# A change to a kernel

A Trainium2 kernel in raw Bass. Each change is traced through the code before it is run; then its result is given, and at the end why.

## The inputs

From the reference program:

~~~python
D_MODEL = 1024
BATCH = 1
SEQ = 128
DEPTH = 2
DEC_BATCH = 1
DEC_SEQ = 512
PAST_LEN = 128
GRID_W = 64
HEAD_DIM = 64
A_HEADS = 6
A_KV = 2
A_GRP = A_HEADS // A_KV
C_HEADS = 6
C_KV = 2
C_GRP = C_HEADS // C_KV
B_GROUPS = 4
B_GROUP_CH = 64
B_WIDTH = B_GROUPS * B_GROUP_CH
A_Q = A_HEADS * HEAD_DIM
A_KVW = A_KV * HEAD_DIM
C_Q = C_HEADS * HEAD_DIM
C_KVW = C_KV * HEAD_DIM
N_BRANCH = 3
WINDOW = 128
BLOCK = 128
CHUNK = 128
N_EXPERTS = 16
EXPERT_FF = 1024
CAP_FACTOR = 2
ROPE_THETA = 10000.0
ROPE_FREQS = HEAD_DIM // 4
EPS = 1e-6
SPLIT_SIZES = (A_Q, A_KVW, A_KVW, B_WIDTH, B_WIDTH, C_Q, C_KVW, C_KVW, N_BRANCH * D_MODEL)
SPLIT_IDX = tuple(int(i) for i in np.cumsum(SPLIT_SIZES)[:-1])
IN_WIDTH = sum(SPLIT_SIZES)
kernel_name = 'hybrid_diffusion_prefix_step'
_drawn_inputs = setup_inputs
def setup_inputs(seed: int = 0) -> dict:
    key = jax.random.key(seed)
    ks = iter(jax.random.split(key, 40))
    def nrm(shape, scale=1.0):
        return jax.random.normal(next(ks), shape, jnp.float32) * scale
    def gain(shape):
        return 1.0 + nrm(shape, 0.02)
    D, E, F = D_MODEL, N_EXPERTS, EXPERT_FF
    return {
        'x_prompt': nrm((BATCH, SEQ, D)),
        'x_sample': nrm((DEC_BATCH, DEC_SEQ, D)),
        'cache_a_k': nrm((DEC_BATCH, DEPTH, PAST_LEN, A_KV, HEAD_DIM)),
        'cache_a_v': nrm((DEC_BATCH, DEPTH, PAST_LEN, A_KV, HEAD_DIM)),
        'cache_c_k': nrm((DEC_BATCH, DEPTH, PAST_LEN, C_KV, HEAD_DIM)),
        'cache_c_v': nrm((DEC_BATCH, DEPTH, PAST_LEN, C_KV, HEAD_DIM)),
        'c': nrm((DEC_BATCH, D)),
        'c_ctx': nrm((D,)),
        'norm1_g': gain((DEPTH, D)),
        'w_mod': nrm((DEPTH, D, 6 * D), 0.5 * D ** -0.5),
        'b_mod': nrm((DEPTH, 6 * D), 0.01),
        'w_in': nrm((DEPTH, D, IN_WIDTH), D ** -0.5),
        'a_q_norm': gain((DEPTH, HEAD_DIM)),
        'a_k_norm': gain((DEPTH, HEAD_DIM)),
        'a_sink': nrm((DEPTH, A_HEADS), 0.5),
        'b_v_norm': gain((DEPTH, B_WIDTH)),
        'b_ws': nrm((DEPTH, B_GROUPS, CHUNK, CHUNK), CHUNK ** -0.5),
        'b_bs': gain((DEPTH, B_GROUPS, CHUNK)),
        'c_q_norm': gain((DEPTH, HEAD_DIM)),
        'c_k_norm': gain((DEPTH, HEAD_DIM)),
        'w_a_o': nrm((DEPTH, A_Q, D), A_Q ** -0.5),
        'w_b_o': nrm((DEPTH, B_WIDTH, D), B_WIDTH ** -0.5),
        'w_c_o': nrm((DEPTH, C_Q, D), C_Q ** -0.5),
        'w_out': nrm((DEPTH, D, D), D ** -0.5),
        'norm2_g': gain((DEPTH, D)),
        'w_router': nrm((DEPTH, D, E), D ** -0.5),
        'b_router': nrm((DEPTH, E), 0.01),
        'w_gate': nrm((DEPTH, E, D, F), D ** -0.5),
        'w_up': nrm((DEPTH, E, D, F), D ** -0.5),
        'w_down': nrm((DEPTH, E, F, D), F ** -0.5),
    }
def setup_inputs(seed=0):
    import zlib
    import numpy as np
    out = dict(_drawn_inputs(seed))
    spreads = {}
    factors = {'cache_a_k': 5.161,
     'cache_a_v': 4.39,
     'cache_c_k': 7.808,
     'cache_c_v': 7.114,
     'norm1_g': 2.931,
     'b_mod': 3.751,
     'a_q_norm': 8.0,
     'a_k_norm': 2.729,
     'a_sink': 8.0,
     'b_v_norm': 8.0,
     'b_bs': 8.0,
     'c_q_norm': 8.0,
     'c_k_norm': 2.906,
     'norm2_g': 6.106,
     'b_router': 8.0}
    for name, (base, spread) in spreads.items():
        noise = np.random.default_rng([zlib.crc32(name.encode()), seed]).standard_normal(out[name].shape)
        drawn = base * np.exp(spread * noise) if base else spread * noise
        out[name] = jnp.asarray(drawn.astype(out[name].dtype))
    for name, factor in factors.items():
        out[name] = (out[name] * factor).astype(out[name].dtype)
    return out
~~~

## The kernel

This version passes the check below. Parts that the changes do not touch are left out, as marked.

~~~python
from contextlib import ExitStack
import concourse.bass as bass
from concourse import mybir
D = 1024
KB = D // 128
NS = 4
NT = NS + 1
DEPTH = 2
HD = 64
QKV = 1792
AQ, AK, AV, BU, BV, CQ, CK, CV = 0, 384, 512, 640, 896, 1152, 1536, 1664
MOD1, MOD2 = 4, 8
# ... lines 13 to 16 left out
E = 16
PAIRS = E // 2
CS, CP = 64, 16
CE = CS + CP
UB = 4
UNITS_E = 2 * 6 * E
# ... lines 23 to 77 left out
def pair(j):
    n, g = divmod(j, 3)
    br, t = divmod(n, NT)
    if t == NS:
        blocks = [NS]
    elif br == 0:
        blocks = [b for b in (t - 1, t, t + 1) if 0 <= b < NS] + [NT]
    else:
        blocks = list(range(NS)) + [NT]
# ... lines 87 to 95 left out
for t in range(NT):
    put(2 + t, 0, "kc", t)
    put(4 + t, 1, "mlp", t)
    put(5 + t, 1, "mix", t)
for n, (j, gap) in enumerate([(6, 2), (7, 2), (8, 2), (9, 2)] + [(j, gap) for j in range(10, 15) for gap in range(3)] +
                             [(15, 0)]):
    put(j, gap, "proj", n)
LAGGED = lambda s: [x for o in range(20) for x in ([("gate", 20 * s + o)] + ([("proj", 20 * s + o - 1)] if o else []))] + \
    [("proj", 20 * s + 19)]
for n, (kind, i) in enumerate(LAGGED(1)):
    put(15 + (n + 1) // 3, (n + 1) % 3, kind, i)
TAIL = LAGGED(2)
put(NP, 0, *TAIL.pop(0))
put(NP, 1, *TAIL.pop(0))
SIDE_ORDER = [("ws", 0), ("ck", 0)] + [("ka", t) for t in range(NT)] + \
    [x for step in FILL for gap in step for x in gap if x[0] != "gate"] + [x for x in TAIL if x[0] != "gate"]
SIDE = {x: i for i, x in enumerate(SIDE_ORDER)}
NSIDE = len(SIDE_ORDER)
def build(nc, A, outs, scratch):
    f32 = mybir.dt.float32
    u32 = mybir.dt.uint32
    ALU = mybir.AluOpType
    ACT = mybir.ActivationFunctionType
    AX = mybir.AxisListType
    y_all, new_a_k, new_a_v, new_c_k, new_c_v = outs
    xs_d, xn_d, g_d = scratch
    x_out = [xs_d] * (DEPTH - 1) + [y_all]
    ctx = ExitStack()
    with ctx:
        def sb(name, shape, dt=f32):
            return ctx.enter_context(nc.sbuf_tensor(name, shape, dt))
        def sem(name):
            return ctx.enter_context(nc.semaphore(name))
        f32r = mybir.dt.float32r
        with ExitStack() as place:
            ringL = place.enter_context(nc.sbuf_tensor("ringL", [128, RING, KB, 512], f32r))
        ring = sb("ring", [128, RING, KB, 512])
        with ExitStack() as place:
            HTL = place.enter_context(nc.sbuf_tensor("HTL", [128, NT, KB, 128], f32r))
        X = sb("X", [128, NT * D])
        EP = sb("EP", [128, 4 * 640])
        x = X[:, :].rearrange("p (t d) -> p t d", t=NT)
        prob = EP[:, 0:1280].rearrange("p (b n) -> p b n", b=2)
        probT = EP[:, 1280:2560].rearrange("p (b n) -> p b n", b=2)
        sqa = EP[:, 0:NT * 512].rearrange("p (t n) -> p t n", t=NT)
        sqv = EP[:, 0:NT * 256].rearrange("p (t n) -> p t n", t=NT)
        hm = EP[:, 0:2 * D].rearrange("p (b n) -> p b n", b=2)
        upd = EP[:, 0:256]
        junk2 = EP[:, 1024:2048]
        eo = EP[:, 0:2 * D].rearrange("p (b d) -> p b d", b=2)
        aff = EP[:, 0:NT * E].rearrange("p (t e) -> p t e", t=NT)
        slots = EP[0:48, 128:384].rearrange("p (a n) -> p a n", a=2)
        topv = EP[0:48, 640:704]
        slotT = EP[:, 704:800].rearrange("p (a e) -> p a e", a=2)
        rmax = EP[:, 832:837]
        rsum = EP[:, 840:845]
        rrec = EP[:, 848:853]
        affT = EP[0:48, 1024:1536]
        affT2 = EP[0:48, 1536:2048]
        ident = sb("ident", [128, 128])
        mask = sb("mask", [128, 2, 128])
        rope = sb("rope", [128, 2, NT, HD])
        gain = sb("gain", [128, 2, 2, HD])
        vgain = sb("vgain", [128, 256])
        wsT = sb("wsT", [128, 4, 128])
        cacheV = sb("cacheV", [128, 2, 128])
        condT = sb("condT", [128, KB, 32])
        condT2 = sb("condT2", [128, KB, 32])
        fold = sb("fold", [128, 32])
        mcol1 = sb("mcol1", [128, DEPTH, 3 * KB])
        modraw = sb("modraw", [128, 4 * KB])
        modcol = sb("modcol", [128, 2, KB, 2])
        bs = sb("bs", [128, 4])
        sink = sb("sink", [128, 6])
        nsink = sb("nsink", [128, 6])
        brt = sb("brt", [128, E])
# ... lines 172 to 177 stand in the diff
        st100 = sb("st100", [128, NT, 20])
        rs100 = sb("rs100", [128, NT, 20])
        mx = sb("mx", [128, 2, 2])
        nm = sb("nm", [128, 2, 2])
        eb = sb("eb", [128, 2, 2])
        sm = sb("sm", [128, 2, 2])
        es = sb("es", [128, 2, 2])
        den = sb("den", [128, 2])
        rden = sb("rden", [128, 2, 2])
        identr = sb("identr", [128, 128], f32r)
        maskr = sb("maskr", [128, 384], f32r)
        with ExitStack() as first:
            def sa(name, shape, dt=f32, scope=first):
                return scope.enter_context(nc.sbuf_tensor(name, shape, dt))
            with ExitStack() as rounded:
                HTH = sa("HTH", [128, NT, KB, 128], f32r, rounded)
            HT = sa("HT", [128, NT, KB, 128])
            WH = sa("WH", [128, 2, KB, 256], f32r)
            with ExitStack() as rounded:
                Yr = sa("Yr", [128, NT * QKV], f32r, rounded)
            Y = sa("Y", [128, NT * QKV])
            with ExitStack() as rounded:
                SCr = sa("SCr", [128, 4096], f32r, rounded)
            SC = sa("SC", [128, 4096])
            with ExitStack() as rounded:
                QKr = sa("QKr", [128, 8 * 640 + 2 * 768], f32r, rounded)
            QK = sa("QK", [128, 8 * 640 + 2 * 768])
        with ExitStack() as second:
            def sm_(name, shape, dt=f32):
                return second.enter_context(nc.sbuf_tensor(name, shape, dt))
            w_hi = sm_("w_hi", [128, UB, 4, 512], f32r)
            w_lo = sm_("w_lo", [128, UB, 4, 512], f32r)
            xT = sm_("xT", [128, 2, KB, CE], f32r)
            hT = sm_("hT", [128, 2, KB, CE], f32r)
            xg = sm_("xg", [128, 2, D])
            hh = sm_("hh", [128, D])
            sil = sm_("sil", [128, 2, 512])
            g2bc = sm_("g2bc", [128, D])
        gate_s = SC[:, 0:512].rearrange("p (b n) -> p b n", b=2)
        gated = SC[:, 512:768]
        U = SC[:, 1536:4096]
        modpart2 = U[:, 0:512]
        brow = U[0:4, 512:1536].rearrange("p (b n) -> p b n", b=2)
        nrow2 = U[0:4, 1536:2048]
        rope_tmp = (EP[:, 1280:1792], U[:, 0:512])
        rope_pair = (EP[:, 1792:2560].rearrange("p (b n) -> p b n", b=2), U[:, 1536:2304].rearrange("p (b n) -> p b n", b=2))
        g1bc = U[:, 0:2 * D].rearrange("p (s d) -> p s d", s=2)
        modpart1 = (SC[:, 0:512], SC[:, 768:1280])
        HT_chunk = HT[:, :, :, :].rearrange("p t k n -> p (t k n)")[:, 0:KB * 512].rearrange("p (k n) -> p k n", k=KB)
        y = Y[:, :].rearrange("p (t c) -> p t c", t=NT)
        merged = Y[:, :].rearrange("p (t a c) -> p t a c", t=NT, a=2)[:, :, :, 0:512]
        x1 = merged
        halves = lambda a: a.rearrange("p (a c) -> p a c", a=2)
        qoT = QK[:, 0:8 * 640].rearrange("p (s n) -> p s n", s=8)
        qoH = QKr[:, 0:8 * 640].rearrange("p (s n) -> p s n", s=8)
        yr = Yr[:, :].rearrange("p (t c) -> p t c", t=NT)
        A_LOW = (2048, 2432, 1536, 3072, 3456)
        kT = QK[:, 8 * 640:8 * 640 + 2 * 768].rearrange("p (b n) -> p b n", b=2)
        xn = QK[:, 0:2 * D].rearrange("p (b d) -> p b d", b=2)
        wsraw = QK[:, 2 * D:2 * D + 512].rearrange("p (g q) -> p g q", g=4)
        ckraw = QK[:, 2 * D + 512:2 * D + 768].rearrange("p (b q) -> p b q", b=2)
        junk1 = QK[:, 3 * D:4 * D]
        modbc = QK[:, 2 * D:6 * D].rearrange("p (a s d) -> p a s d", a=2, s=2)
        condrow = EP[0:16, 1024:1152]
        ps = ctx.enter_context(nc.psum_tensor("ps", [128, 8, 512], f32))
        psf = ps.rearrange("p b n -> p (b n)")
        turned_at = lambda v: 1536 + (512 * (v % 2) if pair(v // 2)[1] == 0 else 0)
        s_pairs = (psf[:, 0:2048].rearrange("p (k c) -> p k c", k=2), psf[:, 0:1792].rearrange("p (k c) -> p k c", k=2))
        ring_ready = [sem(f"ring_ready{s}") for s in range(RING)]
        half_ready = [[sem(f"half_ready{s}{h}") for h in range(2)] for s in range(RING)]
        x_in = [sem(f"x_in{t}") for t in range(NT)]
        rope_in = sem("rope_in")
        cond_in = sem("cond_in")
        const_ready = sem("const_ready")
        par_ready = sem("par_ready")
        PARS = 7
# ... lines 254 to 340 left out
        lo_ready = sem("lo_ready")
        unit_used = sem("unit_used")
# ... lines 343 to 346 left out
        eo_saved = sem("eo_saved")
# ... lines 348 to 356 left out
        def expert_src(l, c, e, h):
            w = (A["w_gate"], A["w_up"], A["w_gate"], A["w_up"], A["w_down"], A["w_down"])[c]
            n = (0, 0, 1, 1, 0, 1)[c]
            return w[l, e].rearrange("(k p) n -> p k n", p=128)[:, 4 * h:4 * h + 4, 512 * n:512 * n + 512]
        def chunk_src(l, c):
            kind, i = c
            k0, k1 = 0, KB
            if kind == "first":
                w, lo, n = A["w_mod"], 512 * i, 512
            elif kind == "next":
                l, w, lo, n = l + 1, A["w_mod"], 512 * i, 512
            elif kind == "mod":
                w, lo, n = A["w_mod"], 512 * (MOD1 + i), 512
            elif kind == "qkv":
                w, lo = A["w_in"], 512 * i
                n = min(512, QKV - lo)
            elif kind == "gate":
                w, lo, n = A["w_in"], QKV + D * STAGES[i // 2] + 512 * (i % 2), 512
            elif kind == "o":
                br = STAGES[i]
                w, lo, n, k0, k1 = A["w_o"], 0, D, BRANCH[br][0], BRANCH[br][-1] + 1
            else:
                w, lo, n = A["w_out"], 512 * i, 512
            return w[l].rearrange("(k p) n -> p k n", p=128)[:, k0:k1, lo:lo + n]
        def slot_as(l, c, k, n, buf=ring):
            return buf[:, SLOT[l][c]].rearrange("p k n -> p (k n)")[:, 0:k * n].rearrange("p (k n) -> p k n", k=k)
        def out_low(k, t):
            if k < 3:
                return SCr[:, A_LOW[t] + 128 * k:A_LOW[t] + 128 * k + 128]
            if k == 5:
                return yr[:, t, CQ + 256:CQ + 384]
            return yr[:, t, BU + 128 * (k % 3):BU + 128 * (k % 3) + 128]
        def quarter(l, v, buf):
            s, q = divmod(v, 4)
            return slot_as(l, ("o", s), len(BRANCH[STAGES[s]]), D, buf)[:, :, 256 * q:256 * q + 256]
        def quarter_hi(l, v):
            n = len(BRANCH[STAGES[v // 4]])
            if v % 2:
                a = SCr[:, 768:768 + 256 * n]
            else:
                a = ringL[:, SLOT[l]["o", v // 4]].rearrange("p k n -> p (k n)")[:, 3 * D:3 * D + 256 * n]
            return a.rearrange("p (k n) -> p k n", k=n)
        def unit_cols(l, u, buf):
            c, h = unit_chunk(u)
            return slot_as(l, c, KB, chunk_src(l, c).shape[2], buf)[:, :, 256 * h:256 * h + 256]
        def arrived(engine, l, c):
            engine.wait_ge(ring_ready[SLOT[l][c]], 16 * (LOADED[l][SLOT[l][c]] + TURN[l][c] + 1))
        def qkv_out(copy, p):
            g = 2 * p
            (u, t), b = qkv_group(g), QBANK[p % 3]
            if g + 1 == QG:
                return copy(y[:, t, 256 * u:256 * u + 256], ps[:, b, 0:256])
            v, s = qkv_group(g + 1)
            if u == v:
                t = min(t, s)
                return copy(y[:, t:t + 2, 256 * u:256 * u + 256], ps[:, b].rearrange("p (t n) -> p t n", t=2))
            return copy(y[:, t, 256 * u:256 * u + 512], ps[:, b])
        def evacuated(engine, l, p):
            for b in range(3):
                n = len(range(b, p + 1, 3))
                if n:
                    engine.wait_ge(g_free[b], l * (QP // 3) + n + 1)
        def raw_of(j, b, first, s):
            if first and b == 0:
                return (s // 2) % RING, (s // 2) // RING
            m = 6 * b - 2 + s // 2
            return m % RING, 4 * j + m // RING
        block = ctx.enter_context(nc.Block())
        @block.sync
        def _(sp):
            sp.dma_start(condrow[0:KB], A["c"][0].rearrange("(k p) -> k p", p=128)).then_inc(cond_in, 16)
            sp.dma_start(condrow[KB:2 * KB], A["c_ctx"].rearrange("(k p) -> k p", p=128)).then_inc(cond_in, 16)
            for l in range(DEPTH):
                def released(c):
                    kind, i = c
                    if kind == "first":
                        sp.wait_ge(m_done, i + 1)
                    elif kind == "next":
                        sp.wait_ge(m_done, (l + 1) * MODS + i + 1)
                    elif kind == "mod":
                        sp.wait_ge(m_done, l * MODS + MOD1 + i + 1)
                    elif kind == "qkv":
                        sp.wait_ge(g_done, l * QG + min(2 * NT * (i + 1), QG))
                    elif kind == "gate":
                        sp.wait_ge(gt_done, l * GROUPS_G + 2 * NT * (i + 1))
                    elif kind == "o":
                        sp.wait_ge(side_done, l * NSIDE + SIDE["proj", 20 * i + 19] + 1)
                    else:
                        sp.wait_ge(wo_done, l * (WU * NT) + 2 * NT * (i + 1))
                for c, slot in PRE[l]:
                    if BEFORE[l][c] is not None:
                        released(BEFORE[l][c])
                    elif l:
                        sp.wait_ge(lo_ready, l * UNITS_E + 1 - 2 * (RING - 1 - slot))
                    if c == ("mod", 0):
                        sp.wait_ge(x_in[NT - 1], 16 * (l + 1))
                    src = chunk_src(l, c)
# ... lines 454 to 459 stand in the diff
                        expert_half(slot, e, c, h)
                def expert_half(slot, e, c, h):
                    sp.dma_start(ring[:, slot, 4 * h:4 * h + 4], expert_src(l, c, e, h)).then_inc(half_ready[slot][h], 16)
                for c in range(4):
                    if c < RING:
                        released(LAST_PRE[l][c])
                        for h in range(2):
                            expert_half(c, 0, c, h)
                    else:
                        expert_chunk(c, c % RING, 0, c)
                with sp.Fori(1, E) as e:
                    for c in range(FFC):
                        expert_chunk(6 * e - 2 + c, (c + 1) % RING, e if c < 4 else e - 1, c)
                for c in (4, 5):
                    expert_chunk(6 * E - 6 + c, (c + 6 * E - 6) % RING, E - 1, c)
        @block.gpsimd
        def _(pool):
            pool.memset(ident[:, :], 0.0).then_inc(pool_step, 1)
            pool.memset(mask[:, :, :], 0.0).then_inc(pool_step, 1)
            pool.wait_ge(pool_step, 2)
            pool.affine_select(out=ident[:, :], in_=ident[:, :], compare_op=ALU.not_equal, fill=1.0, base=0,
                               pattern=[[-1, 128]], channel_multiplier=1).then_inc(const_ready, 1)
            pool.affine_select(out=mask[:, 0], in_=mask[:, 0], compare_op=ALU.is_ge, fill=-1.0e30, base=0,
                               pattern=[[1, 128]], channel_multiplier=-1).then_inc(const_ready, 1)
            pool.affine_select(out=mask[:, 1], in_=mask[:, 1], compare_op=ALU.is_ge, fill=-1.0e30, base=0,
                               pattern=[[-1, 128]], channel_multiplier=1).then_inc(const_ready, 1)
            pool.dma_start(mcol1[:, :, :], A["mod1_cols"]).then_inc(mcol1_in, 16)
            for l in range(DEPTH):
                def par(dst, src):
                    pool.dma_start(dst, src).then_inc(par_ready, 16)
                def raw(dst, src):
                    pool.dma_start(dst, src).then_inc(raw_ready, 16)
                def load_params(l):
                    par(gain.rearrange("p a b d -> p (a b d)"), A["qk_gain"][bass.ds(l, 1)].to_broadcast([128, 4 * HD]))
                    par(vgain[:, :], A["b_v_norm"][bass.ds(l, 1)].to_broadcast([128, 256]))
                    par(sink[:, :], A["a_sink"][bass.ds(l, 1)].to_broadcast([128, 6]))
                    par(brt[:, :], A["b_router"][bass.ds(l, 1)].to_broadcast([128, E]))
                    par(bs[:, :], A["b_bs"][l])
                    par(cacheV[:, :, :], A["cache_v"][l])
                    par(wr[:, :, :], A["w_router"][l].rearrange("(k p) n -> p k n", p=128))
                if l == 0:
                    pool.wait_ge(x_in[NT - 1], 16)
                raw(wsraw, A["b_ws"][l].rearrange("g p q -> p g q"))
                raw(ckraw, A["cache_k"][l])
                if l == 0:
                    load_params(0)
                def load_bias(i):
                    for h in range(2):
                        c = 2 * D + 512 * (2 * i + h)
                        pool.dma_start(brow[2 * h:2 * h + 2, i % 2], A["b_mod"][bass.ds(l, 1), c:c + 512]
                                       .to_broadcast([2, 512])).then_inc(bias_in[i % 2], 16)
                def store_row(i):
                    pool.wait_ge(mrow_ready, l * (MOD2 // 2) + i + 1)
                    settle(pool, 2)
                    a = (0, 2, 3, 1)[i]
                    for h in range(2):
                        pool.dma_start(g_d[:, a, 512 * h:512 * h + 512], brow[2 * h:2 * h + 2, i % 2]).then_inc(g_saved, 16)
                    if i + 2 < MOD2 // 2:
                        pool.wait_ge(g_saved, 16 * (l * MOD2 + 2 * i + 2))
                        settle(pool, 2)
                        load_bias(i + 2)
                def gain_qk(br, t):
                    base = (AQ, CQ)[br]
                    if t == 0:
                        pool.wait_ge(sq_ready, l * 3 + (1, 3)[br])
                    for i, (lo, n) in enumerate(((0, 6), (384, 2))):
                        yh = y[:, t, base + lo:base + lo + 64 * n].rearrange("p (h d) -> p h d", h=n)
                        pool.tensor_tensor(yh, yh, gain[:, br, i:i + 1].to_broadcast([128, n, HD]), ALU.mult
                                           ).then_inc(gained, 1)
                def save_kv(br):
                    pool.wait_ge(qk_ready, l * 2 * NT + NT * (br + 1))
                    settle(pool, 2)
                    for dst, c in (((new_a_k, AK), (new_a_v, AV)), ((new_c_k, CK), (new_c_v, CV)))[br]:
                        pool.dma_start(dst[0, l].rearrange("s k d -> s (k d)"), y[:, NS, c:c + 128]
                                       ).then_inc(kv_saved[br], 16)
                for i in range(2):
                    load_bias(i)
                for i in range(2):
                    pool.dma_start(nrow2[2 * i:2 * i + 2], A["norm2_g"][bass.ds(l, 1), 512 * i:512 * i + 512].to_broadcast([2, 512])
# ... lines 539 to 545 left out
                if l == 0:
                    pool.dma_start(xs_d[0:512], A["x_sample"][0]).then_inc(x_saved, 16)
                    pool.dma_start(xs_d[512:640], A["x_prompt"][0]).then_inc(x_saved, 16)
# ... lines 549 to 568 left out
                for t in range(NT):
                    pool.wait_ge(hq_done, l * HQ + H_M + 2 * t + 2)
                    settle(pool, 2)
                    pool.dma_start(x1[:, t], xs_d[128 * t:128 * t + 128].rearrange("p (a c) -> p a c", a=2)
# ... lines 573 to 602 left out
                def scatter(e):
                    for h in range(2):
                        pool.wait_ge(out_evac[h], l * E + e + 1)
                    if l or e:
                        pool.wait_ge(eo_saved, 16 * (l * E + e))
                    settle(pool, 2)
                    pool.indirect_dma_start(x_out[l], bass.IndirectOffsetOnAxis(ap=idx[0:CE, e:e + 1], axis=0),
                                            eo[0:CE, e % 2], None, compute_op=ALU.add).then_inc(eo_saved, 16)
# ... lines 611 to 614 left out
                for e in range(E):
                    if e + 3 < E:
                        gather(e + 3)
                    scatter(e)
                pool.wait_ge(eo_saved, 16 * E * (l + 1))
        @block.tensor
        def _(pe):
            pe.sem_inc(unit_used, UB)
            pe.wait_ge(const_ready, 3)
            pe.wait_ge(cond_silu, 1)
            nc.tensor.transpose(ps[:, 7, 0:16], condrow, ident[0:16, 0:16]).then_inc(cond_done, 1)
            pe.wait_ge(cond_ready, 1)
            def transposes(bank, srcs, done):
                for i, s in enumerate(srcs):
                    last = nc.tensor.transpose(ps[:, bank, 128 * i:128 * i + 128], s, ident[:, :])
                last.then_inc(done, 1)
            for l in range(DEPTH):
# ... lines 632 to 695 left out
                for g in range(QG):
# ... lines 697 to 705 left out
                    if g == NT:
# ... lines 707 to 709 left out
                        if l:
                            for h in range(2):
                                pe.wait_ge(out_evac[h], l * E)
# ... lines 713 to 725 left out
                def scores(j):
# ... lines 727 to 746 left out
                    if own == 4:
                        part(1, 0, 1, True).then_inc(bank_shared, 1)
                        part(1, 1, 3, True)
                        pe.wait_ge(bank_shared, l * NS * 3 + j - NP // 2 + 1)
# ... lines 751 to 755 left out
                    if br == 0 and t < NS:
# ... lines 757 to 761 left out
                def turn(v):
# ... lines 763 to 771 left out
                    for i in range(n):
                        last = nc.tensor.transpose(psf[:, at + 128 * i:at + 128 * i + 128],
                                                   prob[:, v % 2, 128 * i:128 * i + 128], ident[:, :])
# ... lines 775 to 865 left out
                def route(t, part=range(KB)):
                    for h in range(2):
                        pe.wait_ge(hq_free[h], l * (HQ // 2) + 2 * NT + t + 2)
                    for k in part:
                        last = nc.tensor.matmul(ps[:, 6, E * t:E * t + E], HT[:, t, k], wr[:, k],
# ... lines 871 to 899 left out
                for t in range(NS):
                    nc.tensor.transpose(ps[0:E, 7, 128 * t:128 * t + 128], aff[:, t], ident[:, :])
                nc.tensor.matmul(ps[32:48, 6, 0:128], aff[:, NS], ident[:, :], start=True, stop=True,
# ... lines 903 to 908 left out
                pe.wait_ge(slots_ready, l + 1)
                settle(pe, 0)
                for a in range(2):
                    last = nc.tensor.transpose(ps[:, 7, 48 * a:48 * a + 48], slots[:, a], ident[0:48, 0:48])
                last.then_inc(slott_done, 1)
                def turn_rows(j, b, use):
                    pe.wait_ge(xg_ready[b], l * (8 * E) + (j * 16 + 16))
                    for h in range(2):
                        pe.wait_ge(mq_free[h], l * 32 + use + 1)
                        turn_part([xg[0:CE, b, 512 * h + 128 * i:512 * h + 128 * i + 128] for i in range(4)], 4 + h)
                def turn_part(srcs, bank):
                    for i, s in enumerate(srcs):
                        last = nc.tensor.transpose(ps[:, bank, CE * i:CE * i + CE], s, ident[0:CE, 0:CE])
                    last.then_inc(mq_done, 1)
                def chunk(n, u0, lhs, bank):
                    for half in range(2):
                        pe.wait_ge(lo_ready, l * UNITS_E + n + (half + 2))
                        for k in range(4):
                            kb, u = 4 * half + k, u0 + half
                            for i, (a, w) in enumerate(((0, w_hi), (0, w_lo), (1, w_hi))):
                                last = nc.tensor.matmul(ps[0:CE, bank], lhs[:, a, kb], w[:, u, k],
                                                        start=kb == 0 and i == 0, stop=kb == KB - 1 and i == 2)
                        last.then_inc(unit_used, 1)
                def step(j, b, first, last_pair):
                    e = 2 * j + b
                    start = b == 0 and first
                    n = 0 if start else 12 * e - 4
                    for h in range(2):
                        pe.wait_ge(mq_free[h], l * 32 + (2 if start else 2 * e + 1))
                    for h in range(2):
                        if not start:
                            pe.wait_ge(sil_ready, l * 32 + (2 * e - 1 + h))
                        chunk(n + 4 * h, 0, xT, h)
                        if not start:
                            pe.wait_ge(hh_ready, l * 32 + (2 * e - 1 + h))
                        chunk(n + 4 * h + 2, 2, xT, 2 + h)
                    if not (b and last_pair):
                        turn_rows(j + b, 1 - b, 2 * e + 1)
                    if b and last_pair:
                        down(e, n + 8, 0)
                        turn_hidden(e, 2)
                        down(e, n + 8, 1)
                    else:
                        if not start:
                            for h in range(2):
                                down(e, n + 8, h)
                        turn_hidden(e, 3)
                def turn_hidden(e, freed):
                    for h in range(2):
                        pe.wait_ge(hh_ready, l * 32 + (2 * e + h + 1))
                        pe.wait_ge(mq_free[h], l * 32 + (2 * e + freed))
                        turn_part([hh[0:CE, 512 * h + 128 * i:512 * h + 128 * i + 128] for i in range(4)], 4 + h)
                def down(e, n, h):
                    if h == 0:
                        for b in range(2):
                            pe.wait_ge(mq_free[b], l * 32 + (2 * e + 2))
                    pe.wait_ge(out_evac[h], l * E + (e - 1))
                    chunk(n + 2 * h, 2 * h, hT, 6 + h)
                pe.wait_ge(moe_init, l * 2 + 2)
                if ahead:
                    pe.wait_ge(col1_ready, l + 2)
                turn_rows(0, 0, 0)
                step(0, 0, True, False)
                step(0, 1, True, False)
                with pe.Fori(1, PAIRS - 1) as j:
                    step(j, 0, False, False)
                    step(j, 1, False, False)
                step(PAIRS - 1, 0, False, True)
                step(PAIRS - 1, 1, False, True)
                for h in range(2):
                    pe.wait_ge(mq_free[h], l * 32 + 33)
                for h in range(2):
                    pe.wait_ge(out_evac[h], l * E + E - 1)
                    chunk(UNITS_E - 4 + 2 * h, 2 * h, xT, 6 + h)
        @block.scalar
        def _(act):
# ... lines 985 to 990 stand in the diff
                    nc.scalar.activation((junk1, halves(junk2))[i], (x, x1)[i][:, t], ACT.Square, accum_out=st5[:, t:t + 1]).then_inc(ss_ready, 1)
# ... lines 992 to 1001 stand in the diff
                    root(t, rs5[:, t:t + 1], st5[:, t:t + 1])
                def split(u):
                    arrived(act, l, unit_chunk(u)[0])
                    v, w = u - U_GATE, u - U_WO
                    if w >= 2:
                        act.wait_ge(wo_done, l * (WU * NT) + NT * (w - 1))
                    elif v >= 2:
                        act.wait_ge(gt_done, l * GROUPS_G + NT * (v - 1))
                    elif u >= 2:
                        act.wait_ge(g_done, l * QG + NT * (u - 1))
                    nc.scalar.activation(WH[:, u % 2], unit_cols(l, u, ring), ACT.Copy).then_inc(wa_hi, 1)
                def first_part(at, c):
                    act.wait_ge(m_done, at * MODS + c + 1)
                    if at * MOD1 + c > 1:
                        act.wait_ge(col1_done, at * MOD1 + c - 1)
                    nc.scalar.activation(modpart1[c % 2], ps[:, 4], ACT.Copy).then_inc(m_free, 1)
                    act.wait_ge(m_free, at * FREES + c + 1)
                    act.sem_inc(part1_ready, 1)
                def first_cols(at):
                    act.wait_ge(col1_done, (at + 1) * MOD1)
                    if at:
                        act.wait_ge(modcol_ready, at)
                    nc.scalar.activation(modraw[:, :], ps[:, 0, 0:4 * KB], ACT.Copy).then_inc(col1_ready, 1)
# ... lines 1025 to 1045 stand in the diff
                for t in range(NT):
                    s = 0 if t < NS else 1
                    act.wait_ge(hq_done, l * HQ + 2 * t + 1)
                    if t >= 2:
                        act.wait_ge(ht_lo, l * NT + t - 1)
                    for k in range(4):
                        last = nc.scalar.activation(hm[:, t % 2, 128 * k:128 * k + 128], ps[:, 2, 128 * k:128 * k + 128],
                                                    ACT.Identity, bias=modcol[:, 0, k, s:s + 1],
                                                    scale=modcol[:, 1, k, s:s + 1])
                    last.then_inc(hq_free[0], 1)
                    for h in range(2):
                        act.wait_ge(hq_free[h], l * (HQ // 2) + t + 2)
                    nc.scalar.activation(HTH[:, t].rearrange("p k n -> p (k n)"), hm[:, t % 2], ACT.Copy).then_inc(ht_hi, 1)
                    if l == 0 and t < 2:
                        split(t)
                def mod_part(i):
                    act.wait_ge(m_done, l * MODS + MOD1 + 2 * i + 2)
                    if l or i:
                        act.wait_ge(mrow_done, l * (MOD2 // 2) + i)
                    nc.scalar.activation(modpart2, ps[:, 4], ACT.Copy).then_inc(m_free, 1)
                    act.wait_ge(m_free, l * FREES + MOD1 + i + 1)
                    act.sem_inc(part_ready, 1)
                def qk_out(br, t):
                    act.wait_ge(side_done, l * NSIDE + SIDE[("ka", "kc")[br], t] + 1)
                    nc.scalar.activation(qoT[:, 3 * br:3 * br + 3, 128 * t:128 * t + 128],
                                         ps[:, 7, 0:384].rearrange("p (s n) -> p s n", s=3), ACT.Copy)
                    nc.scalar.activation(kT[:, br, 128 * t:128 * t + 128], ps[:, 7, 384:512], ACT.Copy).then_inc(side_free, 1)
                act.wait_ge(ht_lo, l * NT + NT)
                for p in range(QP):
                    if p and p in SPLIT_AT:
                        split(SPLIT_AT[p])
                    if p >= QP - NT:
                        qk_out(0, p - QP + NT)
                    if p % 2 == 0:
                        act.wait_ge(g_done, l * QG + min(2 * p + 2, QG))
                        qkv_out(nc.scalar.copy, p).then_inc(g_free[p % 3], 1)
                        if p and p % 4 == 0:
                            mod_part(p // 4 - 1)
                    if p == 3:
                        act.wait_ge(side_done, l * NSIDE + SIDE["ws", 0] + 1)
                        nc.scalar.activation(wsT.rearrange("p g n -> p (g n)"), ps[:, 7], ACT.Copy).then_inc(side_free, 1)
                        act.wait_ge(side_done, l * NSIDE + SIDE["ck", 0] + 1)
                        nc.scalar.activation(kT[:, :, 640:768], ps[:, 7, 0:256].rearrange("p (b n) -> p b n", b=2),
                                             ACT.Copy).then_inc(side_free, 1)
                    if p == 6:
                        evacuated(act, l, 4)
                        nc.scalar.activation(sqa, y[:, :, AQ:AQ + 512], ACT.Square).then_inc(sq_ready, 1)
                    if p == 8:
                        root(NT, rs100[:, :, 0:8], st100[:, :, 0:8])
                    if p == 14:
                        evacuated(act, l, 12)
                        nc.scalar.activation(y[:, :, BU:BU + 512], y[:, :, BU:BU + 512], ACT.Gelu_apprx_tanh
                                             ).then_inc(gelu_ready, 1)
                        act.wait_ge(gelu_ready, l + 1)
                        act.wait_ge(sq_used, l * 3 + 1)
                        nc.scalar.activation(sqv, y[:, :, BV:BV + 256], ACT.Square).then_inc(sq_ready, 1)
                split(U_GATE + 1)
                evacuated(act, l, QP - 1)
                act.wait_ge(sq_used, l * 3 + 2)
                act.wait_ge(side_done, l * NSIDE + SIDE["ka", NT - 1] + 1)
                nc.scalar.activation(sqa, y[:, :, CQ:CQ + 512], ACT.Square).then_inc(sq_ready, 1)
                def exps(j, kv):
                    t, br, g, blocks = pair(j)
                    n, b, v = 128 * len(blocks), j % 2, 2 * j + kv
                    s_pair = s_pairs[br]
                    act.wait_ge(nm_ready, l * NP + j + 1)
                    if l or v >= 2:
                        act.wait_ge(pt_done, l * UNITS + v - 1)
                    nc.scalar.activation(prob[:, kv, 0:n], s_pair[:, kv, 0:n], ACT.Exp, bias=nm[:, b, kv:kv + 1],
                                         scale=SCALE, accum_out=sm[:, b, kv:kv + 1]).then_inc(e_ready, 1)
                    if br == 0 and kv:
                        nc.scalar.activation(es[:, b], eb[:, b], ACT.Exp).then_inc(es_ready, 1)
                def turned(j):
                    n = 128 * len(pair(j)[3])
                    act.wait_ge(pt_done, l * UNITS + 2 * j + 2)
                    if l or j:
                        act.wait_ge(pv_done, l * NP + j)
                    at = turned_at(2 * j + 1)
                    nc.scalar.activation(probT[:, 1, 0:n], psf[:, at:at + n], ACT.Copy).then_inc(pt_evac[1], 1)
                def gate(o):
# ... lines 1126 to 1130 left out
                    if s == 0:
                        if q < 2 and t == NS:
# ... lines 1133 to 1203 left out
                if l + 1 < DEPTH:
                    first_part(l + 1, 0)
# ... lines 1206 to 1208 left out
                if l + 1 < DEPTH:
                    for c in range(1, MOD1):
                        first_part(l + 1, c)
                    first_cols(l + 1)
                def hi(n, u, raw):
                    act.wait_ge(half_ready[raw[0]][u % 2], 16 * l * (E * FFC // RING) + 16 * (raw[1] + 1))
                    act.wait_ge(unit_used, l * UNITS_E + (n + 1))
                    nc.scalar.activation(w_hi[:, u % UB], ring[:, raw[0], 4 * (u % 2):4 * (u % 2) + 4],
                                         ACT.Copy).then_inc(hi_ready, 1)
                def used(n):
                    act.wait_ge(unit_used, l * UNITS_E + (n + 1 + UB))
# ... lines 1220 to 1254 left out
                hi(UNITS_E - 1, 3, raw_of(PAIRS - 1, 1, False, 15))
        @block.vector
        def _(dve):
            for s in (g_free[0], g_free[1], g_free[2], wo_free[0], wo_free[1], side_free, hq_free[0], hq_free[1],
                      mq_free[0], mq_free[1], lo_ready, ss_ready):
# ... lines 1260 to 1267 left out
            nc.vector.tensor_reduce(fold[:, :], ident.rearrange("p (j s) -> p s j", j=4), axis=AX.X, op=ALU.add
                                    ).then_inc(fold_ready, 1)
            nc.vector.tensor_copy(identr[:, :], ident[:, :])
            nc.vector.tensor_copy(maskr[:, 0:128], mask[:, 0])
            nc.vector.tensor_scalar(maskr[:, 128:256], ident[:, :], 0.0, None, ALU.mult)
# ... lines 1273 to 1275 left out
            for l in range(DEPTH):
# ... lines 1277 to 1288 left out
                def h_out(t):
                    s = 0 if t < NS else 1
# ... lines 1291 to 1524 left out
                def h2(t):
                    s = 0 if t < NS else 1
# ... lines 1527 to 1539 left out
                for w, t in [(w, t) for w in range(2) for t in range(NT)] + [(w, t) for t in range(NT) for w in (2, 3)]:
# ... lines 1541 to 1543 left out
                        s = 0 if t < NS else 1
# ... lines 1545 to 1560 left out
                bc = lambda a: a[:, :, None].to_broadcast([128, NT, E])
                link(TT(aff, ps[:, 6, 0:NT * E].rearrange("p (t e) -> p t e", t=NT), brt[:, None, :].to_broadcast([128, NT, E]), ALU.add))
# ... lines 1563 to 1570 left out
                nc.vector.tensor_copy(affT[0:E, :], ps[0:E, 7])
# ... lines 1572 to 1589 left out
                nc.vector.tensor_copy(idx[0:CS, :], slotT[0:CS, 0, 0:E])
                TS(idx[CS:CE, :], slotT[CS:CE, 0, 32:48], 512.0, None, ALU.add).then_inc(idx_ready, 1)
                nc.vector.tensor_copy(colv[0:CS, :], slotT[0:CS, 1, 0:E])
# ... lines 1593 to 1595 left out
                def lo(n, u, raw):
                    dve.wait_ge(hi_ready, l * UNITS_E + (n + 1))
                    TT(w_lo[:, u % UB], ring[:, raw[0], 4 * (u % 2):4 * (u % 2) + 4], w_hi[:, u % UB].bitcast(f32),
                       ALU.subtract).then_inc(lo_ready, 1)
# ... lines 1600 to 1604 left out
                def weighted(e, b, h, n, first=False):
                    dve.wait_ge(unit_used, l * UNITS_E + (n + 1 + UB))
                    if h == 0 and not first:
                        dve.wait_ge(eo_saved, l * (16 * E) + (16 * e - 16))
# ... lines 1609 to 1611 left out
                def step(j, b, first, last_pair):
# ... lines 1613 to 1615 left out
                    for s in range(8 if start else 12):
                        if s in (4, 8) or (s == 7 and start):
                            h = 0 if s == 4 else 1
                            dve.wait_ge(sil_ready, l * 32 + (2 * e + h + 1))
                            dve.wait_ge(unit_used, l * UNITS_E + (n + 4 * h + 4 + UB))
# ... lines 1621 to 1647 left out
                weighted(E - 2, 0, 1, UNITS_E - 5)
                lo(UNITS_E - 1, 3, raw_of(PAIRS - 1, 1, False, 15))
                weighted(E - 1, 1, 0, UNITS_E - 3)
                weighted(E - 1, 1, 1, UNITS_E - 1)
def kernel(**inputs):
# ... lines 1653 to 1668 left out
    for t in range(NS):
# ... lines 1670 to 1683 left out
    scratch = [nc.dram_tensor(n, s, f32, kind="Internal").ap()
# ... lines 1685 to 1689 left out
~~~

## The check

Each version is built for the chip and then run in the instruction-level simulator with its race detector on. The run must end, and the outputs must be finite and agree with the reference within bounds. A version can fail by a data race, a semaphore race, a deadlock, NaN or inf, wrong values, a read of memory that it has not written, or a refusal by the build. The simulator fills memory that was never written with NaN and refuses most reads of bytes that still belong to an earlier tile.

## Change 1, to the kernel above

~~~diff
--- before.py
+++ after.py
@@ -172,6 +172,7 @@
         wr = sb("wr", [128, KB, E])
         topi = sb("topi", [48, CS], u32)
         idx = sb("idx", [128, E], u32)
+        warm = sb("warm", [128, 1])
         colv = sb("colv", [128, E])
         st5 = sb("st5", [128, NT])
         rs5 = sb("rs5", [128, NT])
@@ -454,6 +455,9 @@
                     sp.dma_start(slot_as(l, c, src.shape[1], src.shape[2]), src).then_inc(ring_ready[slot], 16)
                     if c == ("first", 2):
                         sp.dma_start(HT_chunk, chunk_src(l, ("first", 3))).then_inc(first3_in, 16)
+                        for t in range(2, NS):
+                            sp.dma_start(x[:, t], A["x_sample"][0, 128 * t:128 * t + 128]).then_inc(x_in[t], 16)
+                        sp.dma_start(x[:, NS], A["x_prompt"][0]).then_inc(x_in[NS], 16)
                 def expert_chunk(m, slot, e, c):
                     for h in range(2):
                         sp.wait_ge(lo_ready, l * UNITS_E + 2 * m - 4 + h)
@@ -985,6 +989,7 @@
             act.wait_ge(cond_in, 32)
             nc.scalar.activation(condrow, condrow, ACT.Silu).then_inc(cond_silu, 1)
             act.wait_ge(cond_ready, 1)
+            nc.scalar.activation(warm[:, :], ident[:, 0:1], ACT.Sqrt)
             for l in range(DEPTH):
                 def square(i, t):
                     act.wait_ge(ss_ready, l * 2 * NT + (i * NT + t + 1))
@@ -992,10 +997,6 @@
                 def root(i, out, src):
                     act.wait_ge(ms_ready, l * ROOTS + i + 1)
                     nc.scalar.activation(out, src, ACT.Sqrt).then_inc(sd_ready, 1)
-                if l:
-                    act.wait_ge(eo_saved, 16 * E * l)
-                    for t in range(NT):
-                        act.dma_start(x[:, t], xs_d[128 * t:128 * t + 128]).then_inc(x_in[t], 16)
                 def norm(t):
                     act.wait_ge(x_in[t], l * 16 + 16)
                     square(0, t)
@@ -1025,21 +1026,25 @@
                 if l == 0:
                     first_part(0, 0)
                     arrived(act, 0, ("first", 1))
-                    for t in range(NS):
+                    for t in range(2):
                         act.dma_start(x[:, t], A["x_sample"][0, 128 * t:128 * t + 128]).then_inc(x_in[t], 16)
-                    act.dma_start(x[:, NS], A["x_prompt"][0]).then_inc(x_in[NS], 16)
                     act.dma_start(rope[:, :, :, :], A["rope"]).then_inc(rope_in, 16)
                     first_part(0, 1)
-                    for t in range(3):
+                    for t in range(2):
                         norm(t)
                     first_part(0, 2)
+                    norm(2)
+                    first_part(0, 3)
                     for t in range(3, NT):
                         norm(t)
-                    first_part(0, 3)
                     first_cols(0)
                 else:
                     split(0)
                     split(1)
+                    nc.scalar.activation(warm[:, :], ident[:, 0:1], ACT.Sqrt)
+                    act.wait_ge(eo_saved, 16 * E * l)
+                    for t in range(NT):
+                        act.dma_start(x[:, t], xs_d[128 * t:128 * t + 128]).then_inc(x_in[t], 16)
                     for t in range(NT):
                         norm(t)
                 act.wait_ge(modcol_ready, l + 1)
~~~

### Trace

1. Hunks in order.
   - (a) A new buffer `warm`, [128, 1] f32.
   - (b) On sp, after chunk ("first", 2): loads of x[:, 2], x[:, 3] and x[:, NS], incrementing x_in[2], x_in[3] and x_in[4] by 16.
   - (c) On act, a Sqrt from `ident[:, 0:1]` into `warm` before the layer loop.
   - (d) On act, the `if l:` block goes: a wait on eo_saved for 16 * E * l, then five x loads.
   - (e) In layer 0 on act: x loads for t = 0, 1 only, with the norms reordered around first_part(0, 2) and first_part(0, 3).
   - (f) In layer 1 on act: split(0), split(1), a Sqrt into `warm`, and only then the eo_saved wait, the x loads and the norms.

2. Space, in bytes per partition. RING must be 3, because slot `(c + 1) % RING` for chunk `6 * e - 2 + c` needs 6e - 3 divisible by RING.
   - ring 49152, X 20480 and EP 10240 give 79872.
   - The small buffers from `ident` to `maskr` sum to 15856.
   - The `first` scope is HT 20480 + WH 16384 + Y 35840 + SC 16384 + QK 26624 = 115712.
   - The total is 211440, against about 208 KiB = 212992. That leaves more than 1,000 bytes. `warm` takes 4, or 32 if rounded up, so it fits.

3. Is the source of the first Sqrt written? `ident` comes from Pool's affine_select, which increments const_ready. PE waits const_ready for 3 and then increments cond_done on its transpose. Act waits cond_ready, which PE also waits for after that transpose. The setter of cond_ready is in left-out lines. Its name and place suggest it follows cond_done, and nothing printed contradicts that. Operands are SBUF fp32, legal for ScalarE, and nobody reads `warm`.

4. Layer 0 x loads. sp issues first 0, 1, 2, the HT_chunk load, then x[2], x[3] and x[4]. x_in[4] reaches 16 once. The sp wait `x_in[NT - 1], 16 * (l + 1)` sits at ("mod", 0). If that chunk follows ("first", 2), the x loads are already issued. The PRE order is left out, but mod chunks come after the first chunks in m_done's numbering (MOD1 + i). Nothing printed makes this wait circular. Pool's wait on x_in[NT - 1] for 16 is met by the same load.

5. Could two producers of x_in[2] confuse a wait? sp adds 16 in layer 0 and act adds 16 in layer 1. Act issues its load only after its own norm(2) of layer 0 has waited for 16, so 16 can be met only by sp's load and 32 only by both.

6. Norm order in layer 0: norm 0, 1, part 2, norm 2, part 3, norm 3, 4.
   - first_part(0, 3) waits m_done for 4 and col1_done for 2.
   - first_part(0, 2) waits m_done for 3 and col1_done for 1.
   - Those come from PE and need only earlier parts, already handed over.
   - The norms wait on ms_ready in the order t = 0..4, as before.
   - DVE's order against these is left out. Since act still emits squares and parts each in rising order, no cycle shows in the printed lines.

7. Layer 1: which waits did the removed block give the instructions after it? Before, act waited for eo_saved at 256, then ran split(0). Scatter 15 follows out_evac[h] at 16, which follows DVE's `weighted(E - 1, 1, 1, UNITS_E - 1)`, which waits unit_used for 191 + 1 + 4 = 196. So that wait put split(0) after every expert matmul. Now split(0) comes first. Its own waits: u = 0 and u = 1 fail `u >= 2`, and v and w are negative, so only `arrived` remains.

8. What does split write? `WH[:, u % 2]`. WH lives in scope `first`, which has closed before `second` opens, so the two share bytes. The same stacking makes ringL and ring coincide.
   - Offsets in `first`: HT 0..20480, WH 20480..36864. WH[:, 0] is 20480..28672 and WH[:, 1] is 28672..36864.
   - Offsets in `second`: w_hi is 4 units of 8192, at 0..32768, and w_lo is at 32768..65536. Unit 2 of w_hi is 16384..24576, unit 3 is 24576..32768 and unit 0 of w_lo is 32768..40960.
   - So split(0) overwrites halves of w_hi units 2 and 3. split(1) overwrites the rest of w_hi unit 3 and half of w_lo unit 0.

9. Who still reads those bytes? PE ends layer 0 with `chunk(UNITS_E - 4 + 2 * h, 2 * h, xT, 6 + h)`. h = 0 reads units 0 and 1 (n = 188, 189); h = 1 reads units 2 and 3 (n = 190, 191), both w_hi and w_lo. unit_used starts at 4, so these finish at counts 193 to 196.

10. Does anything order split(0) after them? Act's last layer 0 instruction is `hi(UNITS_E - 1, 3, ...)`, which waits unit_used for 192. That proves units up to n = 187 are used, and not 188 to 191. Its queue position therefore gives no cover for the last four.

11. Does the arrival of the qkv chunk give cover? A layer 1 chunk with BEFORE None waits `lo_ready >= l * UNITS_E + 1 - 2 * (RING - 1 - slot)`: 189, 191 or 193 for slots 0, 1, 2. lo_ready is raised by DVE's subtraction into w_lo. Even 193 says only that w_lo unit 191 has been produced. It is what PE itself waits for (`n + (half + 2)` = 193 at n = 190, half = 1) before it starts reading unit 3. So DMA and PE are released by the same increment, and PE's read is not ordered before the chunk lands. A released() wait instead would name layer 1 work of an earlier chunk; the PRE tables are left out, but the first three slots of layer 1 have no such work except through lo_ready. In a lower slot, DVE's own read of w_hi unit 3 for n = 191 is unordered too.

12. Are there later waits on act between hi(191) and split(0)? The printed head of the layer loop holds only function definitions (square, root, norm, split, first_part, first_cols), then `if l == 0:` and `else: split(0)`. None executes a wait. The Trainium skill's architecture page says engines run their own streams and synchronize only through semaphores, so the missing edge has no substitute.

13. Remaining hazards. If ("mod", 0) were ahead of ("qkv", 0) in PRE[1], sp would wait x_in[4] for 32 while act waits in split(0) for the chunk: a hang. That order is left out, and the original early splits suggest qkv first. The x loads themselves still follow the eo_saved wait, so X and xs_d stay ordered. The second write of `warm` is on act again, nothing consumes it, and act's own `m_free` waits in `first_part` come between the two writes and cover the first.

14. Weighing. The PE reads of w_hi units 2 and 3 against act's write of WH[:, 0] lack any ordering edge, whatever the timing of the 2 MiB load. A wrong value would need the write to actually land early, while the race detector needs only the missing order. The hang depends on an unseen table and ranks lower. The forecast is a data race at the start of layer 1.

Verdict before the run: it fails with a data race (chance of passing: 7 in 100).

### Result

The version read memory that it had not written, or went out of bounds.

~~~text
RuntimeError: Attempt to read data for sbuf tensor w_hi (id: 55) accessed memory that's potentially conflicting with
  - WH (line 192, 
~~~

## Trying a fix

Steps 7 to 10 found this fault: with the `eo_saved` wait moved, layer 1's `split(0)` and `split(1)` write `WH` over `w_hi` before the last expert matmuls read it. The message names that pair; it is cut after WH's line 192. The repair must order these reads before `split(0)`.

~~~diff
--- before.py
+++ after.py
@@ -1040,4 +1040,5 @@
                     first_cols(0)
                 else:
+                    act.wait_ge(unit_used, l * UNITS_E + UB)
                     split(0)
                     split(1)
~~~

For l = 1 the wait is for 192 + 4 = 196, the count after PE's last layer 0 unit. DVE's last read of `w_hi` precedes that through `lo_ready`. WH overlaps only `w_hi` and `w_lo`, so `eo_saved` may stay later. Layer 1 adds no unit before act proceeds, and space is unchanged. The risk left is a hidden order: `("mod", 0)` ahead of `("qkv", 0)` would hang, but the conflict with WH suggests that `split(0)` did run. Chance of passing: 88 in 100.

The patched version passed the check.

The run confirms that one wait for `unit_used` at 196 removes the refusal and that no hang lay behind it; the patched version was not run on a chip. It cures the fault and keeps the late `eo_saved` wait, giving up the splits' overlap with PE's last four units. "before the last expert matmuls read it" goes beyond the message, which names no reader: DVE's last `lo` reads `w_hi` too.

## Why change 1 failed

The deciding rule is the aliasing of the two scopes in the code, together with the rule of the Trainium skill's architecture page that engines synchronize only through semaphores. Before the change, act's `eo_saved` wait stood in front of the splits and covered PE's last matmuls through `out_evac` and the scatter. A chip has no edge in its place either, so its last expert could multiply overwritten weights (not run).

The trace in hindsight. The missing order was reached in steps 7 to 12, and their numbers recount correctly. Step 14 named the wrong form of failure, a data race. It says "A wrong value would need the write to actually land early, while the race detector needs only the missing order", and so set the early write aside without testing how the check reports it.

Step 8 had established that `WH` and `w_hi` are separately named tensors on the same bytes. The check states that the simulator "refuses most reads of bytes that still belong to an earlier tile", so a write of one followed by a read of the other can stop the run. Step 14 never put that rule beside step 8. The printed code alone does not settle which of the two accesses comes first, but the ownership refusal deserved to be weighed against a data race.

Step 11 also claims that the first three slots of layer 1 have no earlier work to name except through `lo_ready`; that rests on tables not printed and was not established. The repair does not need it: the patched version adds one wait on `unit_used`, which covers DVE's last subtraction as well, because PE waits for `lo_ready` before its last unit. The hang of step 13 did not occur.

To carry over. When a wait is moved below work that writes a buffer sharing bytes with another scope's buffer, list every last reader and writer of the old buffer that the wait covered. If the two are separately named tensors, weigh the simulator's ownership refusal beside a plain data race.
